# A change to a kernel

A Trainium2 kernel in Tile. Each change is traced through the code before it is run; then its result is given, and at the end why.

## The inputs

From the reference program:

~~~python
D_MODEL = 1024
BATCH = 1
SEQ = 128
DEPTH = 1
DEC_BATCH = 1
DEC_SEQ = 1024
PAST_LEN = 256
GRID_W = 64
N_HEADS_A = 4
HEAD_K = 128
HEAD_V = 128
D_A = N_HEADS_A * HEAD_V
CONV_K = 5
CHUNK = 64
N_GROUPS_B = 4
POOL_WINDOWS = (2, 4, 8, 16)
D_B = 512
GROUP_B = D_B // N_GROUPS_B
D_FF = 2816
N_MOD = 6
EPS = 1e-6
D_IN = 4 * D_A + 4 * N_HEADS_A + D_B + 2 * D_MODEL
kernel_name = "hybrid_deltanet_pool_diffusion_step"
_drawn_inputs = setup_inputs
def setup_inputs(seed: int = 0) -> dict:
    key = jax.random.key(seed)
    ks = jax.random.split(key, 24)
    f32 = jnp.float32
    def nrm(k, shape, scale):
        return jax.random.normal(k, shape, f32) * scale
    dt = jnp.exp(jax.random.uniform(ks[14], (DEPTH, 2, N_HEADS_A), f32, math.log(1e-3), math.log(1e-1)))
    return {
        'x_prompt': nrm(ks[0], (BATCH, SEQ, D_MODEL), 1.0),
        'x_sample': nrm(ks[1], (DEC_BATCH, DEC_SEQ, D_MODEL), 1.0),
        'state_delta': nrm(ks[2], (DEC_BATCH, DEPTH, 2, N_HEADS_A, HEAD_K, HEAD_V), HEAD_K ** -0.5),
        'c': nrm(ks[3], (DEC_BATCH, D_MODEL), 1.0),
        'c_ctx': nrm(ks[4], (D_MODEL,), 1.0),
        'w_mod': nrm(ks[5], (DEPTH, D_MODEL, N_MOD * D_MODEL), 0.5 * D_MODEL ** -0.5),
        'b_mod': nrm(ks[6], (DEPTH, N_MOD * D_MODEL), 0.01),
        'g_pre_mix': 1.0 + nrm(ks[7], (DEPTH, D_MODEL), 0.02),
        'g_post_mix': 1.0 + nrm(ks[8], (DEPTH, D_MODEL), 0.02),
        'g_pre_ffn': 1.0 + nrm(ks[9], (DEPTH, D_MODEL), 0.02),
        'g_post_ffn': 1.0 + nrm(ks[10], (DEPTH, D_MODEL), 0.02),
        'w_in': nrm(ks[11], (DEPTH, D_MODEL, D_IN), D_MODEL ** -0.5),
        'conv_w': nrm(ks[12], (DEPTH, CONV_K, 3 * D_A), CONV_K ** -0.5),
        'a_log': jnp.log(jax.random.uniform(ks[13], (DEPTH, 2, N_HEADS_A), f32, 1.0, 16.0)),
        'dt_bias': dt + jnp.log(-jnp.expm1(-dt)),
        'g_onorm': 1.0 + nrm(ks[15], (DEPTH, HEAD_V), 0.02),
        'w_a_proj': nrm(ks[16], (DEPTH, D_A, D_MODEL), D_A ** -0.5),
        'w_pool': nrm(ks[17], (DEPTH, N_GROUPS_B, GROUP_B, GROUP_B), GROUP_B ** -0.5),
        'pool_scale': 1.0 + nrm(ks[18], (DEPTH, D_B), 0.02),
        'w_b_proj': nrm(ks[19], (DEPTH, D_B, D_MODEL), D_B ** -0.5),
        'w_o': nrm(ks[20], (DEPTH, D_MODEL, D_MODEL), D_MODEL ** -0.5),
        'w_up': nrm(ks[21], (DEPTH, D_MODEL, 2 * D_FF), D_MODEL ** -0.5),
        'w_down': nrm(ks[22], (DEPTH, D_FF, D_MODEL), D_FF ** -0.5),
    }
def setup_inputs(seed=0):
    import zlib
    import numpy as np
    out = dict(_drawn_inputs(seed))
    spreads = {}
    factors = {'state_delta': 5.954,
     'b_mod': 2.935,
     'g_post_mix': 8.0,
     'g_pre_ffn': 22.248,
     'g_post_ffn': 32.565,
     'g_onorm': 37.376,
     'pool_scale': 25.844}
    for name, (base, spread) in spreads.items():
        noise = np.random.default_rng([zlib.crc32(name.encode()), seed]).standard_normal(out[name].shape)
        drawn = base * np.exp(spread * noise) if base else spread * noise
        out[name] = __import__('jax').numpy.asarray(drawn.astype(out[name].dtype))
    for name, factor in factors.items():
        out[name] = (out[name] * factor).astype(out[name].dtype)
    return out
~~~

## The kernel

This version passes the check below. Parts that the changes do not touch are left out, as marked.

~~~python
from collections import deque
from contextlib import ExitStack
import numpy as np
import concourse.bass as bass
import concourse.tile as tile
from concourse import mybir
from concourse._compat import with_exitstack
F32 = mybir.dt.float32
F32R = mybir.dt.float32r
AF = mybir.ActivationFunctionType
ALU = mybir.AluOpType
PSUM = bass.MemoryType.PSUM
DRAM = bass.MemoryType.DRAM
P = 128
D = 1024
T_CTX = 128
T_LAT = 1024
T = T_CTX + T_LAT
NT = T // P
CH = 384
NCH = T // CH
H = 4
NFF = 22
GRID_W = 64
GRID_H = T_LAT // GRID_W
WINDOWS = (2, 4, 8, 16)
SL = 1160
EPS = 1e-6
SCALE = 128.0 ** -0.5
F_TR, F_GK, F_D1, F_SUB, F_D2, F_M, F_S1, F_S2, F_S3 = 500, 500, 5500, 850, 5500, 1000, 300, 600, 400
OFF_QKV, OFF_Z, OFF_AB, OFF_U, OFF_GA, OFF_GB = 0, 1536, 2048, 2064, 2576, 3600
C_ID, C_SU, C_SL, C_NU, C_NL, C_SEL = [P * i for i in range(6)]
NCONST = C_SEL + 2
C_U, C_L, C_ONE = 0, P, 2 * P
def tokpos(t):
    return t if t < T_CTX else t + 2
# ... lines 37 to 46 left out
    sums = np.concatenate([u, lo, np.ones((P, P), np.float32)], axis=1)
    rc = np.zeros((4, T), np.float32)
    def counts(n, w):
        t = np.arange(n)
        return np.clip(t + w - w // 2, 0, n) - np.clip(t - w // 2, 0, n)
# ... lines 52 to 62 left out
def hybrid_layer(ctx: ExitStack, tc: tile.TileContext, ins, outs, dbg=None):
    nc = tc.nc
    PE, DVE, ACT, POOL, SP = nc.tensor, nc.vector, nc.scalar, nc.gpsimd, nc.sync
    I = ins
    y_ctx, y_lat, new_state = outs
    const = ctx.enter_context(tc.tile_pool(name="const", bufs=1))
    slots = ctx.enter_context(tc.tile_pool(name="slots", bufs=33))
    wts = ctx.enter_context(tc.tile_pool(name="wts", bufs=2))
    tmp = ctx.enter_context(tc.tile_pool(name="tmp", bufs=4))
    ps = ctx.enter_context(tc.tile_pool(name="ps", bufs=3, space=PSUM))
    dram = ctx.enter_context(tc.tile_pool(name="dram", bufs=1, space=DRAM))
    uid = [0]
    def slot(dtype=F32, name="s"):
        uid[0] += 1
        return slots.tile([P, SL], dtype, tag="s", name=f"{name}{uid[0]}")
    def small(shape, tag, bufs=4, dtype=F32):
        uid[0] += 1
        return tmp.tile(shape, dtype, tag=tag, bufs=bufs, name=f"{tag}{uid[0]}")
    def psd(name="d"):
        uid[0] += 1
        return ps.tile([P, 512], F32, tag="d", bufs=5, name=f"{name}{uid[0]}")
    def psg(name="g"):
        uid[0] += 1
        return ps.tile([P, 512], F32, tag="g", bufs=3, name=f"{name}{uid[0]}")
    def v3(ap, a, b, o=0):
        return ap[:, o:o + a * b].rearrange("p (a b) -> p a b", b=b)
    def bc_mid(ap, n):
        return ap.rearrange("p (o n) -> p o n", o=1).to_broadcast([ap.shape[0], n, ap.shape[1]])
    def bc_last(ap, n):
        return ap.rearrange("p (n o) -> p n o", o=1).to_broadcast([ap.shape[0], ap.shape[1], n])
# ... lines 93 to 96 left out
    def w_load():
# ... lines 98 to 102 left out
        t = wts.tile([P, 1024], F32, tag="raw", bufs=2, name=f"wraw{i}")
# ... lines 104 to 109 left out
        SP.dma_start(out=v, in_=src)
        wraw[i] = (t, n)
    def w_split():
# ... lines 113 to 119 left out
        hi = wts.tile([P, 1024], F32R, tag="hi", bufs=2, name=f"whi{i}")
        lo = wts.tile([P, 1024], F32R, tag="lo", bufs=2, name=f"wlo{i}")
# ... lines 122 to 124 left out
    def w_get():
        i = wstate["used"]
        while wstate["split"] <= i:
            w_split()
        wstate["used"] += 1
        return wsplit.pop(i)
    def w_ahead():
        while wstate["split"] <= wstate["used"] and wstate["split"] < len(wq):
            w_split()
        while wstate["raw"] < wstate["split"] + 2 and wstate["raw"] < len(wq):
            w_load()
    def split(src, hi, lo):
        ACT.activation(out=hi, in_=src, func=AF.Copy)
        DVE.tensor_tensor(out=lo, in0=src, in1=hi.bitcast(F32), op=ALU.subtract)
# ... lines 139 to 158 left out
        DVE.reciprocal(out=r, in_=s)
        DVE.tensor_tensor(out=a, in0=r, in1=r, op=ALU.mult)
        DVE.tensor_tensor(out=a, in0=a, in1=x, op=ALU.mult)
        DVE.tensor_scalar(out=a, in0=a, scalar1=-0.5, scalar2=1.5, op0=ALU.mult, op1=ALU.add)
        DVE.tensor_tensor(out=y, in0=r, in1=a, op=ALU.mult)
# ... lines 164 to 168 left out
    def rstd_cols(ss, n):
        x = small([P, 16], "rsx", 2)[:, 0:n]
        DVE.tensor_scalar(out=x, in0=ss, scalar1=1.0 / D, scalar2=EPS, op0=ALU.mult, op1=ALU.add)
        return sqrt_cols(x, n, True)
    def sumsq(src, acc):
        j = slot(name="junk")
        n = src.shape[-1]
        ACT.activation(out=j[:, 0:n], in_=src, func=AF.Square, accum_out=acc)
    def dump(name, src):
        if dbg is not None and name in dbg:
            SP.dma_start(out=dbg[name], in_=src)
    with tc.manual_schedule():
        cst = const.tile([P, NCONST], F32, name="cst")
        ident = cst[:, C_ID:C_ID + P]
        SP.dma_start(out=cst, in_=I["consts"])
        vrs = slot(name="vrow")
        vrow, crw, crow, csil = vrs[:, 0:P], vrs[0:60, P:2 * P], vrs[0:16, 2 * P:3 * P], vrs[0:16, 3 * P:4 * P]
        SP.dma_start(out=crow[0:8], in_=I["c_ctx"].rearrange("(k p) -> k p", p=P))
        SP.dma_start(out=crow[8:16], in_=I["c"][0].rearrange("(k p) -> k p", p=P))
        r = 0
        vpos = {}
        def vload(name, src):
            nonlocal r
            n = src.shape[0]
            SP.dma_start(out=vrow[r:r + n], in_=src)
            vpos[name] = r
            r += n
        mod_src = I["w_mod"][0]
        def mod_load(v, n):
            tiles = []
            for kp in range(4):
                t = slot(name="wm")
                c0 = v * D + n * 512
                SP.dma_start(out=t[:, 0:D].rearrange("p (k n) -> p k n", k=2),
                             in_=mod_src[2 * kp * P:(2 * kp + 2) * P, c0:c0 + 512].rearrange("(k p) n -> p k n", p=P))
                tiles.append(t)
            return tiles
        def x_src(t):
            return I["x_prompt"][0] if t == 0 else I["x_sample"][0][(t - 1) * P:t * P]
        def x_load(c):
            out = []
            for t in range(3 * c, 3 * c + 3):
                x = slot(name="x")
                SP.dma_start(out=x[:, 0:D], in_=x_src(t))
                out.append(x)
            return out
        wm_t = []
        def wm_load():
            s, v, kk = len(wm_t) // 4, 1 - len(wm_t) // 2 % 2, len(wm_t) % 2
            t = slot(name="wm")
            c0 = v * D + s * 256
            SP.dma_start(out=t[:, 0:D].rearrange("p (k n) -> p k n", k=4),
                         in_=mod_src[kk * 512:(kk + 1) * 512, c0:c0 + 256].rearrange("(k p) n -> p k n", p=P))
            wm_t.append(t)
        xt = [x_load(0), x_load(1)]
        for _ in range(4):
# ... lines 225 to 231 left out
        SP.dma_start(out=crw, in_=I["conv_w"][0].rearrange("t (m p) -> (t m) p", p=P))
# ... lines 233 to 238 left out
        def wcol(src, off, nk, n=P):
            wq.append((src[:, :, off:off + n], (P, nk, n)))
        GORD = (3, 2, 1, 0)
        gates = [(kind, m) for m in range(8) for kind in "ba"]
        GATES = (gates[0:3], gates[3:6], gates[6:10], gates[10:16])
# ... lines 244 to 264 left out
        PH = 2
        NPH = NFF // PH
# ... lines 267 to 276 left out
        for _ in range(3):
# ... lines 278 to 282 left out
        cT = const.tile([P, 8, 32], F32, name="cT")
        POOL.memset(cT, 0.0)
        DVE.tensor_copy(out=cT[:, :, 0:2], in_=pt[:, 0:16].rearrange("p (c k) -> p k c", c=2))
        vcol = const.tile([P, nvec], F32, name="vcol")
        ccol = const.tile([P, 60], F32, name="ccol")
        sc1b = const.tile([P, 8], F32, name="sc1b")
        def vectors():
            pt = psd("vt")
            PE.transpose(pt[:, 0:nvec], vrow[0:nvec], ident[0:nvec, 0:nvec])
            ACT.copy(out=vcol, in_=pt[:, 0:nvec])
            PE.transpose(pt[:, P:P + 60], crw, ident[0:60, 0:60])
            ACT.copy(out=ccol, in_=pt[:, P:P + 60])
            b = vpos["b_mod"] + 8
            DVE.tensor_scalar(out=sc1b, in0=vcol[:, b:b + 8], scalar1=1.0, scalar2=None, op0=ALU.add)
        pad = [const.tile([P, 1158], F32, name=f"pad{i}") for i in range(2)]
# ... lines 298 to 302 left out
        def vc(name, i):
            return vcol[:, vpos[name] + i:vpos[name] + i + 1]
        def mod_half(part, n, tiles):
            if True:
                pm = psd("mod")
                for k in range(8):
                    g = 32 * (k % 4)
                    PE.matmul(pm[g:g + 32, :], cT[:, k, :], tiles[k // 2][:, (k % 2) * 512:(k % 2 + 1) * 512],
                              start=(k < 4), stop=(k >= 4), tile_position=(0, g))
                DVE.tensor_copy(out=part[:, n * 512:(n + 1) * 512], in_=pm)
        def mod_cols(v, part, out):
            pm = psd("modc")
            for k in range(8):
                PE.matmul(pm[:, 2 * k:2 * k + 2], part[:, k * P:(k + 1) * P], cst[:, C_SEL:C_SEL + 2],
                          start=True, stop=True)
            b = vcol[:, vpos["b_mod"] + 8 * v:vpos["b_mod"] + 8 * v + 8]
            DVE.tensor_tensor(out=out, in0=pm[:, 0:16].rearrange("p (k c) -> p c k", c=2),
                              in1=bc_mid(b, 2), op=ALU.add)
        grow_d = dram.tile([4, D], F32, name="grow_d")
        def mod_rows(v, part, g_name, slot_i):
            ga, gb = slot(name="gra")[0:2, 0:D], slot(name="grb")[0:2, 0:D]
            SP.dma_start(out=ga, in_=I["b_mod"][0:1, v * D:(v + 1) * D].to_broadcast([2, D]))
            SP.dma_start(out=gb, in_=I[g_name].to_broadcast([2, D]))
            for n in range(2):
                pm = psd("modr")
                PE.matmul(pm[0:2, :], cst[:, C_SEL:C_SEL + 2], part[:, n * 512:(n + 1) * 512], start=True, stop=True)
                cs = slice(n * 512, (n + 1) * 512)
                DVE.tensor_tensor(out=ga[:, cs], in0=pm[0:2, :], in1=ga[:, cs], op=ALU.add)
                DVE.tensor_tensor(out=ga[:, cs], in0=ga[:, cs], in1=gb[:, cs], op=ALU.mult)
            SP.dma_start(out=grow_d[2 * slot_i:2 * slot_i + 2, :], in_=ga)
        A1 = const.tile([P, 2, 8], F32, name="A1")
        B1 = const.tile([P, 2, 8], F32, name="B1")
        A2 = const.tile([P, 2, 8], F32, name="A2")
        B2 = const.tile([P, 2, 8], F32, name="B2")
        def make_A(A, gname):
            g = vcol[:, vpos[gname]:vpos[gname] + 8]
            DVE.tensor_scalar(out=A, in0=A, scalar1=1.0, scalar2=None, op0=ALU.add)
            DVE.tensor_tensor(out=A, in0=A, in1=bc_mid(g, 2), op=ALU.mult)
        stat = const.tile([P, 6, 16], F32, name="stat")
        def x_norm(c):
            for i in range(3):
                sumsq(xt[c][i][:, 0:D], stat[:, 0, 3 * c + i:3 * c + i + 1])
            rs = rstd_cols(stat[:, 0, 3 * c:3 * c + 3], 3)
            for i in range(3):
                DVE.tensor_scalar(out=xt[c][i][:, 0:D], in0=xt[c][i][:, 0:D], scalar1=rs[:, i:i + 1], scalar2=None,
                                  op0=ALU.mult)
# ... lines 349 to 374 left out
        def norm_tile(c, xs, A, B, k, hi, lo):
            pt = psd("xT")
            for i in range(3):
                PE.transpose(pt[:, i * P:(i + 1) * P], xs[i][:, k * P:(k + 1) * P], ident)
            for a, b, cond in ([(0, P, 0), (P, CH, 1)] if c == 0 else [(0, CH, 1)]):
                split_scaled(pt[:, a:b], A[:, cond, k:k + 1], B[:, cond, k:k + 1], hi[:, a:b], lo[:, a:b])
        def norm_steps(c, xs, A, B, dst):
            for k in range(8):
                norm_tile(c, xs, A, B, k, *dst(k))
                yield
        bg = deque()
        def flush_bg():
            while bg:
                bg.popleft()()
        def gemm(nk, act, evac, m=P, w=None, chunks=range(NCH)):
            hi, lo = w or w_get()
            for c in chunks:
                pt = psg()
                o = pt[0:m, 0:CH]
                for k in range(nk):
                    a_hi, a_lo = act(k, c)
                    wh, wl = hi[:, k * m:(k + 1) * m], lo[:, k * m:(k + 1) * m]
                    PE.matmul(o, wh, a_hi, start=(k == 0), stop=False)
                    PE.matmul(o, wh, a_lo, start=False, stop=False)
                    PE.matmul(o, wl, a_hi, start=False, stop=(k == nk - 1))
                    if c == 0 and k == 1 and w is None:
                        w_ahead()
                    if bg:
                        bg.popleft()()
                    yield 490
                evac(c, o)
        def h_at(k, c):
            return h_hi[k][:, c * CH:(c + 1) * CH], h_lo[k][:, c * CH:(c + 1) * CH]
        def conv_task(dst, m):
            pb = pad[pad_i[0] % 2]
            pad_i[0] += 1
            def evac(c, o):
                if c == 0:
                    ACT.copy(out=pb[:, 2:130], in_=o[:, 0:128])
                    ACT.copy(out=pb[:, 132:388], in_=o[:, 128:384])
                else:
                    ACT.copy(out=pb[:, 4 + c * CH:4 + (c + 1) * CH], in_=o)
            yield from gemm(8, h_at, evac)
            w = [ccol[:, t * 12 + m:t * 12 + m + 1] for t in range(5)]
            n = 1154
            ACT.activation(out=dst[:, 0:n], in_=pb[:, 0:n], func=AF.Copy, scale=w[0])
            def tap(t):
                DVE.scalar_tensor_tensor(out=dst[:, 0:n], in0=pb[:, t:t + n], scalar=w[t], in1=dst[:, 0:n],
                                         op0=ALU.mult, op1=ALU.add)
            def tap_pool(t):
                x = slot(name="tap")
                POOL.tensor_scalar(out=x[:, 0:n], in0=pb[:, t:t + n], scalar1=w[t], scalar2=None, op0=ALU.mult)
                POOL.tensor_tensor(out=dst[:, 0:n], in0=dst[:, 0:n], in1=x[:, 0:n], op=ALU.add)
            for t in range(1, 5):
                bg.append(lambda t=t: (tap_pool if m < 4 and m else tap)(t))
            bg.append(lambda: silus.append(dst) if m < 4 and m else
                      ACT.activation(out=dst[:, 0:n], in_=dst[:, 0:n], func=AF.Silu))
        silus = []
        def silu_pending():
            while silus:
                t = silus.pop()
                ACT.activation(out=t[:, 0:1154], in_=t[:, 0:1154], func=AF.Silu)
# ... lines 437 to 453 left out
        def pool_group(g, u, eng, queue):
            w = WINDOWS[g]
            p = w // 2
            def q(f, **kw):
                queue.append(lambda: getattr(eng, f)(**kw))
            rcb = slot(name="rc")
            s = slot(name="plS")
            t0 = slot(name="plA")
            t1 = slot(name="plB")
            SP.dma_start(out=rcb[:, 0:T], in_=I["rc"][g:g + 1].to_broadcast([P, T]))
            def pads(v, lo, hi):
                queue.append(lambda: eng.memset(lo, 0.0))
                queue.append(lambda: eng.memset(hi, 0.0))
            pads(t0, t0[:, 0:p], t0[:, p + T_CTX:p + T_CTX + p])
            q("tensor_copy", out=t0[:, p:p + T_CTX], in_=u[:, 0:T_CTX])
            window_sum(q, t0, t1, T_CTX, w, lambda t, a, b: t[:, a:b], s[:, 0:T_CTX])
            LW = GRID_W + w
            for half in range(2):
                nr = GRID_H // 2
                a0 = T_CTX + half * nr * GRID_W
                va, vb = v3(t0, nr, LW), v3(t1, nr, LW)
                pads(va, va[:, :, 0:p], va[:, :, p + GRID_W:LW])
                q("tensor_copy", out=va[:, :, p:p + GRID_W], in_=v3(u, nr, GRID_W, a0))
                window_sum(q, va, vb, GRID_W, w, lambda t, a, b: t[:, :, a:b], v3(s, nr, GRID_W, a0))
            LH = GRID_H + w
            grid = v3(s, GRID_H, GRID_W, T_CTX)
            for half in range(2):
                ncol = GRID_W // 2
                va, vb = v3(t0, LH, ncol), v3(t1, LH, ncol)
                cs = slice(half * ncol, (half + 1) * ncol)
                pads(va, va[:, 0:p], va[:, p + GRID_H:LH])
                q("tensor_copy", out=va[:, p:p + GRID_H, :], in_=grid[:, :, cs])
                window_sum(q, va, vb, GRID_H, w, lambda t, a, b: t[:, a:b, :], grid[:, :, cs])
            q("tensor_tensor", out=s[:, 0:T], in0=s[:, 0:T], in1=rcb[:, 0:T], op=ALU.mult)
            q("tensor_tensor", out=s[:, 0:T], in0=s[:, 0:T], in1=u[:, 0:T], op=ALU.subtract)
            d_raw[g] = s
            if eng is DVE:
                queue.append(lambda: pool_split(g))
        def pool_split(g):
            s = d_raw.pop(g)
            hi, lo = slot(F32R, "dh"), slot(F32R, "dl")
            split(s[:, 0:T], hi[:, 0:T], lo[:, 0:T])
            d_act[g] = (hi, lo)
        def u_task(g, early=None):
            u = slot(name="u")
            def evac(c, o):
                ACT.copy(out=u[:, c * CH:(c + 1) * CH], in_=o)
            if early is None:
                yield from gemm(8, h_at, evac)
            else:
                w, acc = early
                for c, o in enumerate(acc):
                    evac(c, o)
                w_ahead()
                if len(acc) < NCH:
                    yield from gemm(8, h_at, evac, w=w, chunks=range(len(acc), NCH))
            if g == 3:
                now = deque()
                pool_group(g, u, POOL, now)
                while now:
                    now.popleft()()
            else:
                pool_group(g, u, DVE, bg)
        abt = []
        def ab_task():
            abt.append(slot(name="ab"))
            abs_ = abt[0][0:16]
            def evac(c, o):
                ACT.copy(out=abs_[:, c * CH:(c + 1) * CH], in_=o)
            yield from gemm(8, h_at, evac, m=16)
        gcol = {}
        gc_d = dram.tile([72, P], F32, name="gc_d")
        def gate_prep(fill):
            pt = psd("abT")
            abs_ = abt.pop()[0:16]
            for c in range(NT):
                PE.transpose(pt[:, c * 16:(c + 1) * 16], abs_[:, c * P:(c + 1) * P], ident[0:16, 0:16])
            dtb = const.tile([P, 8], F32, name="dtb")
            alg = const.tile([P, 8], F32, name="alg")
            SP.dma_start(out=dtb, in_=I["dt_bias"].rearrange("o d h -> o (d h)").to_broadcast([P, 8]))
            SP.dma_start(out=alg, in_=I["a_log"].rearrange("o d h -> o (d h)").to_broadcast([P, 8]))
            ab = pt[:, 0:144].rearrange("p (c j) -> p j c", j=16)
            def col(name):
                t = const.tile([P, 72], F32, name=name)
                gcol[name] = t
                return t
            def w3(t):
                return t.rearrange("p (j c) -> p j c", c=NT)
            xa, ax, e, s2, q, t1 = (slot(name="gp") for _ in range(6))
            xa, ax, e, s2, q, t1 = (t[:, 0:72] for t in (xa, ax, e, s2, q, t1))
            beta = col("beta")
            fill(1500)
            DVE.tensor_tensor(out=w3(xa), in0=ab[:, 0:8, :], in1=bc_last(dtb, NT), op=ALU.add)
            ACT.activation(out=w3(beta), in_=ab[:, 8:16, :], func=AF.Sigmoid)
            DVE.scalar_tensor_tensor(out=ax, in0=xa, scalar=-1.0, in1=xa, op0=ALU.mult, op1=ALU.max)
            ACT.activation(out=e, in_=ax, func=AF.Exp, scale=-1.0)
            DVE.tensor_scalar(out=t1, in0=e, scalar1=2.0, scalar2=None, op0=ALU.add)
            DVE.reciprocal(out=q, in_=t1)
            DVE.tensor_tensor(out=t1, in0=q, in1=e, op=ALU.mult)
            DVE.tensor_tensor(out=s2, in0=t1, in1=t1, op=ALU.mult)
            n_terms = 9
            DVE.tensor_scalar(out=q, in0=s2, scalar1=1.0 / (2 * n_terms + 1), scalar2=None, op0=ALU.mult)
            for i in range(n_terms - 1, 0, -1):
                DVE.scalar_tensor_tensor(out=q, in0=q, scalar=1.0 / (2 * i + 1), in1=s2, op0=ALU.add, op1=ALU.mult)
            DVE.scalar_tensor_tensor(out=q, in0=q, scalar=1.0, in1=t1, op0=ALU.add, op1=ALU.mult)
            DVE.tensor_scalar(out=xa, in0=xa, scalar1=0.0, scalar2=None, op0=ALU.max)
            DVE.scalar_tensor_tensor(out=q, in0=q, scalar=2.0, in1=xa, op0=ALU.mult, op1=ALU.add)
            ACT.activation(out=alg, in_=alg, func=AF.Exp)
            DVE.tensor_scalar(out=alg, in0=alg, scalar1=-1.0, scalar2=None, op0=ALU.mult)
            DVE.tensor_tensor(out=w3(q), in0=w3(q), in1=bc_last(alg, NT), op=ALU.mult)
            fill(4000)
            pc = psd("gc")
            sums = slot(name="sums")
            SP.dma_start(out=sums[:, 0:3 * P], in_=I["sums"])
            PE.matmul(pc[:, 0:36], sums[:, C_U:C_U + P], q[:, 0:36], start=True, stop=True)
            PE.matmul(pc[:, 36:72], sums[:, C_L:C_L + P], q[:, 36:72], start=True, stop=True)
            PE.matmul(pc[:, 72:144], sums[:, C_ONE:C_ONE + P], q, start=True, stop=True)
            gc = col("gc")
            DVE.tensor_copy(out=gc, in_=pc[:, 0:72])
            DVE.tensor_tensor(out=t1, in0=pc[:, 72:144], in1=gc, op=ALU.subtract)
            ACT.activation(out=col("egc"), in_=gc, func=AF.Exp)
            ACT.activation(out=col("edl"), in_=t1, func=AF.Exp)
            ACT.activation(out=col("egl"), in_=pc[:, 72:144], func=AF.Exp)
            DVE.tensor_scalar(out=col("negc"), in0=gcol["egc"], scalar1=-1.0, scalar2=None, op0=ALU.mult)
            fill(1500)
            pr = psd("gcT")
            PE.transpose(pr[0:72, 0:P], gc, ident)
            gr = slot(name="gr")
            DVE.tensor_copy(out=gr[0:72, 0:P], in_=pr[0:72, 0:P])
            SP.dma_start(out=gc_d, in_=gr[0:72, 0:P])
        ya_hi, ya_lo = [None] * 4, [None] * 4
        def ya_load(k):
            s = slot(name="yr")
            SP.dma_start(out=s[:, 0:T], in_=ya_d[k])
            ya_hi[k], ya_lo[k] = slot(F32R, "yah"), slot(F32R, "yal")
            bg.append(lambda: split(s[:, 0:T], ya_hi[k][:, 0:T], ya_lo[k][:, 0:T]))
        sw_d = dram.tile([2, NT, 4, 32, 32], F32, name="sw_d")
        sx_d = dram.tile([2, NT, 4, 32, 32], F32, name="sx_d")
        ya_d = dram.tile([H, P, T], F32, name="ya_d")
        mb_d = dram.tile([8, P, T], F32, name="mb_d")
        sg_d = dram.tile([8, P, T], F32, name="sg_d")
        xn_d = dram.tile([T, D], F32, name="xn_d")
        D_next = {}
        def decay(h):
            out = []
            for d in range(2):
                t = slot(name="D")
                o = (d * 4 + h) * NT
                SP.dma_start(
                    out=v3(t, NT, P),
                    in_=gc_d[o:o + NT].rearrange("(o c) n -> o c n", o=1).to_broadcast([P, NT, P]),
                )
                cm = C_NU if d == 0 else C_NL
                POOL.tensor_tensor(out=v3(t, NT, P), in0=v3(t, NT, P), in1=bc_last(gcol["gc"][:, o:o + NT], P),
                                   op=ALU.subtract)
                POOL.tensor_tensor(out=v3(t, NT, P), in0=v3(t, NT, P), in1=bc_mid(cst[:, cm:cm + P], NT), op=ALU.add)
                out.append(t)
            D_next[h] = out
        def decay_exp(h, d):
            t = D_next[h][d]
            ACT.activation(out=t[:, 0:T], in_=t[:, 0:T], func=AF.Exp)
        def delta_head(h, qC, kC, vC, fill, prev_final):
            def tk(t, c):
                o = tokpos(c * P)
                return t[:, o:o + P]
            def gcs(name, d, c=None):
                o = (d * 4 + h) * NT
                return gcol[name][:, o:o + NT] if c is None else gcol[name][:, o + c:o + c + 1]
# ... lines 622 to 625 left out
            IN = D_next[h]
# ... lines 627 to 629 left out
            for c in range(NT):
# ... lines 631 to 639 left out
                ACT.activation(out=j2, in_=pt[:, 2 * P:3 * P], func=AF.Square, accum_out=ssq[:, c:c + 1])
                fill(F_TR)
            if h == 0:
                for d in range(2):
# ... lines 644 to 661 left out
            W = [slot(name="W") for _ in range(2)]
            for c in range(NT):
                pt = psd("gk")
                PE.matmul(pt[:, 0:P], tk(kC, c), tk(kC, c), start=True, stop=True)
                PE.matmul(pt[:, P:2 * P], tk(kC, c), tk(qC, c), start=True, stop=True)
                fill(F_GK)
                cs = slice(c * P, (c + 1) * P)
                for d in range(2):
# ... lines 670 to 674 left out
            WD = slot(name="WD")
# ... lines 676 to 682 left out
            WB, XB = slot(name="WB"), slot(name="XB")
# ... lines 684 to 688 left out
            POOL.tensor_tensor(out=v3(vT, NT, P), in0=v3(vT, NT, P), in1=bc_last(nk, P), op=ALU.mult)
            next(prev_final, None)
            fill(F_D1)
            wb = WB[0:72, 0:1024].rearrange("p (r s) -> p r s", s=32)
            xb = XB[0:72, 0:1024].rearrange("p (r c) -> p r c", c=32)
            tt = WD
            for s in range(31):
# ... lines 696 to 699 left out
                DVE.tensor_tensor(out=xb[:, s + 1:32, 0:m], in0=xb[:, s + 1:32, 0:m], in1=o, op=ALU.add)
                fill(F_SUB)
            SP.dma_start(out=sx_d.rearrange("d c b r s -> (d c b) (r s)"), in_=XB[0:72, 0:1024])
            X = [slot(name="X") for _ in range(2)]
# ... lines 704 to 707 left out
            XT = v3(XT64, NT, 64)
            POOL.memset(XT64[:, 0:NT * 64], 0.0)
            XS = slot(name="XS")
            XDv = [v3(XS, NT, 32, d * NT * 32) for d in range(2)]
            XTbv, QTv = v3(XS, NT, 32, 2 * NT * 32), v3(XS, NT, 32, 3 * NT * 32)
            next(prev_final, None)
            for d in range(2):
                SP.dma_start(out=XDv[d], in_=sx_d[d].rearrange("c b r s -> (b r) c s"))
# ... lines 716 to 718 left out
            for b in range(2):
                bs = slice(32 * b, 32 * b + 32)
                SP.dma_start(out=XT[bs, :, bs], in_=sx_d[0, :, b].rearrange("c r s -> r c s"))
            fill(F_D2)
            DVE.transpose(out=XTbv, in_=XDv[1])
            for b in range(4):
                bs = slice(32 * b, 32 * b + 32)
                DVE.transpose(out=Xv[0][bs, :, bs], in_=XDv[0][bs])
            for b in range(2):
                bs = slice(32 * b, 32 * b + 32)
                b2 = slice(64 + 32 * b, 96 + 32 * b)
                ACT.copy(out=XT[b2, :, bs], in_=XTbv[b2])
            fill(1000)
            l1a = psd("l1a")
            lv = v3(l1a, NT, 32)
            for c in range(NT):
                for p_, q_ in ((0, 1), (2, 3)):
# ... lines 736 to 738 left out
                    PE.matmul(lv[qq, c], Wv[0][pp, c, qq], XDv[0][pp, c], start=True, stop=True,
                              tile_position=(32 * p_, 32 * q_))
            fill(500)
            DVE.tensor_copy(out=QTv, in_=lv)
            fill(600)
# ... lines 744 to 767 left out
            for c0, c1 in parts:
# ... lines 769 to 774 left out
                DVE.tensor_copy(out=Q2v[:, c0:c1], in_=l2[:, 0:c1 - c0])
                fill(800)
            for c0, c1 in parts:
                l2 = v3(psd("l2b"), 8, 64)
# ... lines 779 to 784 left out
                DVE.tensor_copy(out=Xv[0][lo_, c0:c1, hi_], in_=l2[lo_, 0:c1 - c0])
                fill(800)
            if h == 0:
                for d in range(2):
# ... lines 789 to 798 left out
            S = [None, None]
# ... lines 800 to 802 left out
            sso = small([P, 16], "sso", 2)
            late = []
            def late_o():
                while late:
                    late.pop(0)()
            def update_o(d, c, p4, p5):
                o = oa[:, c * P:(c + 1) * P]
# ... lines 810 to 824 left out
            def step(cf, cb):
# ... lines 826 to 828 left out
                def half(t, d):
                    return t[:, d * P:(d + 1) * P]
                p4 = None
                if not first:
# ... lines 833 to 840 left out
                    for d in range(2):
                        PE.matmul(half(p4, d), tk(qC, cc[d]), S[d], start=True, stop=True)
                    fill(F_S1)
                else:
                    r = [vT[:, 0:P]] * 2
# ... lines 846 to 856 left out
                for d in range(2):
                    c = cc[d]
                    v1[d] = small([P, P], "v1", 3)
                    ACT.activation(out=v1[d], in_=half(p2, d), func=AF.Copy, scale=bp[d][:, c:c + 1])
                fill(F_S2)
                if not last:
                    p3 = psd("p3")
# ... lines 864 to 880 left out
                for d in range(2):
                    late.append(lambda d=d, c=cc[d], a=half(p4, d) if p4 is not None else None, b=half(p5, d):
                                update_o(d, c, a, b))
                fill(F_S3)
            step(0, 0)
            if h + 1 < H:
# ... lines 887 to 898 left out
            def final():
# ... lines 900 to 910 left out
                for c in range(NCH):
# ... lines 912 to 917 left out
                    if h == H - 1:
                        cs = slice(c * CH, (c + 1) * CH)
                        split(ya[:, cs], ya_hi[h][:, cs], ya_lo[h][:, cs])
                    fill(500)
                if h < H - 1:
                    SP.dma_start(out=ya_d[h], in_=ya[:, 0:T])
                dump(f"ya{h}", ya[:, 0:T])
            return final()
        def run(g):
            for _ in g:
                pass
        qkvC = {}
        zC = {}
        def qkv_tasks(h):
            ts = [slot(name="qkv") for _ in range(3)]
            qkvC[h] = ts
            for j in range(3):
                yield from conv_task(ts[j], j * 4 + h)
        def z_task(h):
            z = slot(name="z")
            zC[h] = z
            def evac(c, o):
                ACT.activation(out=z[:, c * CH:(c + 1) * CH], in_=o, func=AF.Silu)
            yield from gemm(8, h_at, evac)
        def pool_proj():
            while len(d_act) < 3:
                bg.popleft()()
            hi, lo = w_get()
            w_ahead()
            pool_split(3)
            for g in (2, 1, 0, 3):
                yh, yl = slot(F32R, "ybh"), slot(F32R, "ybl")
                yb_hi[g], yb_lo[g] = yh, yl
                dh, dl = d_act.pop(g)
                for c in range(NCH):
                    cs = slice(c * CH, (c + 1) * CH)
                    pt = psg()
                    wh, wl = hi[:, g * P:(g + 1) * P], lo[:, g * P:(g + 1) * P]
                    PE.matmul(pt[:, 0:CH], wh, dh[:, cs], start=True, stop=False)
                    PE.matmul(pt[:, 0:CH], wh, dl[:, cs], start=False, stop=False)
                    PE.matmul(pt[:, 0:CH], wl, dh[:, cs], start=False, stop=True)
                    split_scaled(pt[:, 0:CH], vc("pool_scale", g), None, yh[:, cs], yl[:, cs])
                    yield 490
        def yb_at(k, c):
            return yb_hi[k][:, c * CH:(c + 1) * CH], yb_lo[k][:, c * CH:(c + 1) * CH]
        def yb_task(m):
            t = slot(name="sg")
            def evac(c, o):
                ACT.copy(out=t[:, c * CH:(c + 1) * CH], in_=o)
            yield from gemm(4, yb_at, evac)
            SP.dma_start(out=mb_d[m], in_=t[:, 0:T])
        def gb_task(m):
            t = slot(name="sg")
            SP.dma_start(out=t[:, 0:T], in_=mb_d[m])
            def evac(c, o):
                cs = slice(c * CH, (c + 1) * CH)
                ACT.activation(out=o, in_=o, func=AF.Sigmoid)
                DVE.tensor_tensor(out=t[:, cs], in0=o, in1=t[:, cs], op=ALU.mult)
            yield from gemm(8, h_at, evac)
            SP.dma_start(out=mb_d[m], in_=t[:, 0:T])
            dump(f"mb{m}", t[:, 0:T])
        def ga_task(m):
            s = slot(name="sga")
            def evac(c, o):
                ACT.activation(out=s[:, c * CH:(c + 1) * CH], in_=o, func=AF.Sigmoid)
            yield from gemm(8, h_at, evac)
            SP.dma_start(out=sg_d[m], in_=s[:, 0:T])
        def mod_tasks():
            for i, v in enumerate((2, 4, 3, 5)):
                part = slot(name="part")
                for n in range(2):
                    tiles = mod_load(v, n)
                    yield from yb_task(2 * i + n)
                    mod_half(part, n, tiles)
                    yield 1900
                if v == 2:
                    mod_rows(2, part, "g_post_mix", 0)
                elif v == 4:
                    mod_cols(4, part, A2)
                    make_A(A2, "g_pre_ffn")
                elif v == 3:
                    mod_cols(3, part, B2)
                else:
                    mod_rows(5, part, "g_post_ffn", 1)
                yield 2500
        def mark(name):
            done.add(name)
            return
            yield
        done = set()
        def gemm_stream():
            for i, g in enumerate(GORD):
                yield from u_task(g, early[i] if i < 2 else None)
            yield from ab_task()
            yield from mark("ab")
            yield from qkv_tasks(0)
            yield from pool_proj()
            yield from mod_tasks()
            yield from mark("gb")
            for h in range(H):
                if h + 1 < H:
                    yield from qkv_tasks(h + 1)
                    yield from mark(f"qkv{h + 1}")
                yield from z_task(h)
                yield from mark(f"z{h}")
                for kind, m in GATES[h]:
                    yield from (ga_task if kind == "a" else gb_task)(m)
            yield from mark("end")
        stream = gemm_stream()
        debt = [0.0]
        stopped = [None]
        def fill(ns):
            debt[0] += ns
            while debt[0] > 0 and "end" not in done:
                if stopped[0] in done:
                    debt[0] = 0.0
                    return
                x = next(stream, None)
                if x is None:
                    break
                debt[0] -= x
        def until(name):
            while name not in done:
                next(stream, None)
        early = []
        def norm_k(k, c):
            norm_tile(c, xt[c], A1, B1, k, *h_at(k, c))
        def early_mm(k, c, tiles=slice(0, 2)):
            a_hi, a_lo = h_at(k, c)
            for (hi, lo), acc in early[tiles]:
                if c < len(acc):
                    wh, wl = hi[:, k * P:(k + 1) * P], lo[:, k * P:(k + 1) * P]
                    PE.matmul(acc[c], wh, a_hi, start=(k == 0), stop=False)
                    PE.matmul(acc[c], wh, a_lo, start=False, stop=False)
                    PE.matmul(acc[c], wl, a_hi, start=False, stop=(k == 7))
# ... lines 1053 to 1055 left out
        mod = mod_slice(0)
        next(mod)
        next(mod)
        for k in range(2):
            for c in range(2):
                norm_k(k, c)
        early.append((w_get(), [psg()[:, 0:CH] for _ in range(3)]))
        for c in range(2):
            early_mm(0, c)
        x_norm(2)
        for k in range(2):
            norm_k(k, 2)
        early.append((w_get(), [psd()[:, 0:CH] for _ in range(2)]))
        early_mm(0, 2)
        for c in range(2):
            early_mm(0, c, slice(1, 2))
        for k in range(2, 8):
            if k % 2 == 0:
                mod = mod_slice(k // 2)
                next(mod)
                early_mm(k - 1, 0)
                next(mod)
            for c in range(NCH):
                norm_k(k, c)
                if k % 2 or c:
                    early_mm(k - 1, c)
        for c in range(NCH):
            early_mm(7, c)
        xt = None
        until("ab")
        gate_prep(fill)
        until("gb")
        decay(0)
        lo_eng[0] = POOL
        yb_hi = yb_lo = None
        final = iter(())
        for h in range(H):
            if h:
                until(f"qkv{h}")
            flush_bg()
            silu_pending()
            final = delta_head(h, *qkvC.pop(h), fill, final)
            if h + 1 < H:
                until(f"z{h}")
        until("z3")
        next(final)
        until("end")
        def ya_at(k, c):
            return ya_hi[k][:, c * CH:(c + 1) * CH], ya_lo[k][:, c * CH:(c + 1) * CH]
# ... lines 1105 to 1107 left out
        def pa_load(m):
            if m < 8:
                mb_t[m], sg_t[m] = slot(name="mbl"), slot(name="sgl")
                SP.dma_start(out=mb_t[m][:, 0:T], in_=mb_d[m])
                SP.dma_start(out=sg_t[m][:, 0:T], in_=sg_d[m])
        def pa_task(m):
            mb, sg = mb_t.pop(m), sg_t.pop(m)
            def evac(c, o):
                cs = slice(c * CH, (c + 1) * CH)
                ks = slice((m % 3) * CH, (m % 3 + 1) * CH)
                if m % 3 == 0:
                    mh[c][m // 3], ml[c][m // 3] = slot(F32R, "mh"), slot(F32R, "ml")
                DVE.tensor_tensor(out=sg[:, cs], in0=o, in1=sg[:, cs], op=ALU.mult)
                POOL.tensor_tensor(out=mb[:, cs], in0=sg[:, cs], in1=mb[:, cs], op=ALU.add)
                later.append(lambda: split(mb[:, cs], mh[c][m // 3][:, ks], ml[c][m // 3][:, ks]))
                if len(later) > 2:
                    later.popleft()()
            yield from gemm(4, ya_at, evac)
        lo_eng[0] = DVE
        later = deque()
        pa_load(0)
        pa_load(1)
        next(final, None)
        flush_bg()
        for m in range(8):
            pa_load(m + 2)
# ... lines 1134 to 1197 left out
            def dst(k):
                cs = slice((k % 3) * CH, (k % 3 + 1) * CH)
                return h2h[c][k // 3][:, cs], h2l[c][k // 3][:, cs]
            for _ in norm_steps(c, og, A2, B2, dst):
                yield 800
        def weave(main, other):
            for t in other:
                while t > 0:
                    x = next(main, None)
                    if x is None:
                        break
                    t -= x
            for _ in main:
                pass
        run(o_gemm(0))
        weave(o_gemm(1), o_norm(0))
        weave(o_gemm(2), o_norm(1))
        def h2_at(k, c):
            cs = slice((k % 3) * CH, (k % 3 + 1) * CH)
            return h2h[c][k // 3][:, cs], h2l[c][k // 3][:, cs]
        acc_t = [None] * NT
        def up_tile(ff):
            sg = slot(name="sgu")
            fh, fl = slot(F32R, "fh"), slot(F32R, "fl")
            ff.append((fh, fl))
            def evac1(c, o):
                ACT.activation(out=sg[:, c * CH:(c + 1) * CH], in_=o, func=AF.Silu)
            def evac2(c, o):
                cs = slice(c * CH, (c + 1) * CH)
                DVE.tensor_tensor(out=sg[:, cs], in0=o, in1=sg[:, cs], op=ALU.mult)
                ACT.activation(out=fh[:, cs], in_=sg[:, cs], func=AF.Copy)
                POOL.tensor_tensor(out=fl[:, cs], in0=sg[:, cs], in1=fh[:, cs].bitcast(F32), op=ALU.subtract)
            return evac1, evac2
        def ffn_up(ff, late=None):
            for j in range(PH):
                e1, e2 = up_tile(ff)
                if late and j == 0:
                    wg, wu = w_get(), w_get()
                    yield from gemm(8, h2_at, e1, w=wg, chunks=(0, 1))
                    yield from gemm(8, h2_at, e2, w=wu, chunks=(0, 1))
                    late()
                    yield from gemm(8, h2_at, e1, w=wg, chunks=(2,))
                    w_ahead()
                    yield from gemm(8, h2_at, e2, w=wu, chunks=(2,))
                else:
                    yield from gemm(8, h2_at, e1)
                    yield from gemm(8, h2_at, e2)
        def down(t, n, ff, wd):
            ns = slice(n * 512, (n + 1) * 512)
            pt = psd("dn")
            for j in range(PH):
                fh, fl = (x[:, t * P:(t + 1) * P] for x in ff[j])
                wh, wl = wd[0][:, j * 512:(j + 1) * 512], wd[1][:, j * 512:(j + 1) * 512]
                PE.matmul(pt, fh, wh, start=(j == 0), stop=False)
                PE.matmul(pt, fh, wl, start=False, stop=False)
                PE.matmul(pt, fl, wh, start=False, stop=(j == PH - 1))
            if acc_t[t] is None:
                acc_t[t] = slot(name="acc")
            if n not in acc_seen[t]:
                acc_seen[t].add(n)
                DVE.tensor_copy(out=acc_t[t][:, ns], in_=pt)
            else:
                DVE.tensor_tensor(out=acc_t[t][:, ns], in0=pt, in1=acc_t[t][:, ns], op=ALU.add)
# ... lines 1261 to 1263 left out
        def fin_load(t):
            fin_x[t] = slot(name="xn")
            SP.dma_start(out=fin_x[t][:, 0:D], in_=xn_d[t * P:(t + 1) * P])
        def fin_rs(g):
            r = rstd_cols(stat[:, 3, g[0]:g[-1] + 1], len(g))
            for i, t in enumerate(g):
                fin_r[t] = r[:, i:i + 1]
        def fin_out(t, eng, parts=1):
            a, xr = acc_t[t], fin_x.pop(t)
            dst = y_ctx[0] if t == 0 else y_lat[0][(t - 1) * P:t * P]
            for i in range(parts):
                cs = slice(i * D // parts, (i + 1) * D // parts)
                DVE.scalar_tensor_tensor(out=a[:, cs], in0=a[:, cs], scalar=fin_r[t],
                                         in1=G2[0 if t == 0 else 1][:, cs], op0=ALU.mult, op1=ALU.mult)
                eng.tensor_tensor(out=a[:, cs], in0=a[:, cs], in1=xr[:, cs], op=ALU.add)
                SP.dma_start(out=dst[:, cs], in_=a[:, cs])
        last_norm = o_norm(NCH - 1)
        lo_eng[0] = DVE
        for ph in range(NPH):
            ff = []
            if ph == 0:
                weave(ffn_up(ff, lambda: run(last_norm)), last_norm)
                lo_eng[0] = POOL
                G1 = None
# ... lines 1288 to 1320 left out
_INS = ["x_prompt", "x_sample", "state_delta", "c", "c_ctx", "w_mod", "b_mod", "g_pre_mix", "g_post_mix", "g_pre_ffn",
        "g_post_ffn", "w_in", "conv_w", "a_log", "dt_bias", "g_onorm", "w_a_proj", "w_pool", "pool_scale", "w_b_proj",
        "w_o", "w_up", "w_down"]
_OUTS = [((1, 128, 1024), "float32"), ((1, 1024, 1024), "float32"), ((1, 1, 2, 4, 128, 128), "float32")]
def kernel(**inputs):
# ... lines 1326 to 1331 left out
    for name, a in data.items():
        arrays[f"in_{name}_dram"] = a
        ins[name] = nc.dram_tensor(f"in_{name}_dram", a.shape, mybir.dt.from_np(a.dtype), kind="ExternalInput").ap()
    for i, (shape, dtype) in enumerate(_OUTS):
        dt = mybir.dt.from_np(np.dtype(dtype))
        outs.append(nc.dram_tensor(f"out_{i}_dram", shape, dt, kind="ExternalOutput").ap())
# ... lines 1338 to 1342 left out
~~~

## The check

Each version is built for the chip and then run in the instruction-level simulator with its race detector on. The run must end, and the outputs must be finite and agree with the reference within bounds. A version can fail by a data race, a semaphore race, a deadlock, NaN or inf, wrong values, a read of memory that it has not written, or a refusal by the build. The simulator fills memory that was never written with NaN and refuses most reads of bytes that still belong to an earlier tile. Tile gives a tile its slot at its first write; tiles of one tag take their slots in the order in which the code first writes them, while other ready work may be reordered; a deadlock over slots is found when the kernel is built.

## Change 1, to the kernel above

~~~diff
--- before.py
+++ after.py
@@ -539,8 +539,9 @@
                 return t
             def w3(t):
                 return t.rearrange("p (j c) -> p j c", c=NT)
-            xa, ax, e, s2, q, t1 = (slot(name="gp") for _ in range(6))
-            xa, ax, e, s2, q, t1 = (t[:, 0:72] for t in (xa, ax, e, s2, q, t1))
+            gp = slot(name="gp")
+            xa, ax, e, s2, q, t1 = (gp[:, 72 * i:72 * i + 72] for i in range(6))
+            sums, gr = gp[:, 432:432 + 3 * P], gp[0:72, 816:816 + P]
             beta = col("beta")
             fill(1500)
             DVE.tensor_tensor(out=w3(xa), in0=ab[:, 0:8, :], in1=bc_last(dtb, NT), op=ALU.add)
@@ -563,8 +564,7 @@
             DVE.tensor_tensor(out=w3(q), in0=w3(q), in1=bc_last(alg, NT), op=ALU.mult)
             fill(4000)
             pc = psd("gc")
-            sums = slot(name="sums")
-            SP.dma_start(out=sums[:, 0:3 * P], in_=I["sums"])
+            SP.dma_start(out=sums, in_=I["sums"])
             PE.matmul(pc[:, 0:36], sums[:, C_U:C_U + P], q[:, 0:36], start=True, stop=True)
             PE.matmul(pc[:, 36:72], sums[:, C_L:C_L + P], q[:, 36:72], start=True, stop=True)
             PE.matmul(pc[:, 72:144], sums[:, C_ONE:C_ONE + P], q, start=True, stop=True)
@@ -578,9 +578,8 @@
             fill(1500)
             pr = psd("gcT")
             PE.transpose(pr[0:72, 0:P], gc, ident)
-            gr = slot(name="gr")
-            DVE.tensor_copy(out=gr[0:72, 0:P], in_=pr[0:72, 0:P])
-            SP.dma_start(out=gc_d, in_=gr[0:72, 0:P])
+            DVE.tensor_copy(out=gr, in_=pr[0:72, 0:P])
+            SP.dma_start(out=gc_d, in_=gr)
         ya_hi, ya_lo = [None] * 4, [None] * 4
         def ya_load(k):
             s = slot(name="yr")
@@ -928,11 +927,11 @@
                 pass
         qkvC = {}
         zC = {}
-        def qkv_tasks(h):
+        def qkv_tasks(h, wrap=lambda t: t):
             ts = [slot(name="qkv") for _ in range(3)]
             qkvC[h] = ts
             for j in range(3):
-                yield from conv_task(ts[j], j * 4 + h)
+                yield from wrap(conv_task(ts[j], j * 4 + h))
         def z_task(h):
             z = slot(name="z")
             zC[h] = z
@@ -983,13 +982,14 @@
             yield from gemm(8, h_at, evac)
             SP.dma_start(out=sg_d[m], in_=s[:, 0:T])
         def mod_tasks():
-            for i, v in enumerate((2, 4, 3, 5)):
+            for v in (2, 4, 3, 5):
                 part = slot(name="part")
                 for n in range(2):
                     tiles = mod_load(v, n)
-                    yield from yb_task(2 * i + n)
+                    yield
                     mod_half(part, n, tiles)
-                    yield 1900
+                    if n == 0:
+                        yield
                 if v == 2:
                     mod_rows(2, part, "g_post_mix", 0)
                 elif v == 4:
@@ -999,21 +999,30 @@
                     mod_cols(3, part, B2)
                 else:
                     mod_rows(5, part, "g_post_ffn", 1)
-                yield 2500
+                yield
+        mods = mod_tasks()
+        def with_mod(task):
+            next(mods)
+            yield from task
+            next(mods)
+            yield 3000
         def mark(name):
             done.add(name)
             return
             yield
         done = set()
         def gemm_stream():
-            for i, g in enumerate(GORD):
-                yield from u_task(g, early[i] if i < 2 else None)
-            yield from ab_task()
-            yield from mark("ab")
-            yield from qkv_tasks(0)
+            yield from u_task(GORD[0], early[0])
+            yield from u_task(GORD[1], early[1])
+            for g in GORD[2:]:
+                yield from with_mod(u_task(g))
+            yield from with_mod(ab_task())
+            yield from qkv_tasks(0, with_mod)
+            yield from mark("qkv0")
             yield from pool_proj()
-            yield from mod_tasks()
-            yield from mark("gb")
+            for m in range(8):
+                yield from yb_task(m)
+            yield from mark("yb")
             for h in range(H):
                 if h + 1 < H:
                     yield from qkv_tasks(h + 1)
@@ -1082,10 +1091,14 @@
         for c in range(NCH):
             early_mm(7, c)
         xt = None
-        until("ab")
+        until("qkv0")
+        fill(9000)
         gate_prep(fill)
-        until("gb")
         decay(0)
+        fill(16000)
+        flush_bg()
+        silu_pending()
+        until("yb")
         lo_eng[0] = POOL
         yb_hi = yb_lo = None
         final = iter(())
@@ -1240,8 +1253,8 @@
                     w_ahead()
                     yield from gemm(8, h2_at, e2, w=wu, chunks=(2,))
                 else:
-                    yield from gemm(8, h2_at, e1)
-                    yield from gemm(8, h2_at, e2)
+                    yield from with_mod(gemm(8, h2_at, e1)) if late else gemm(8, h2_at, e1)
+                    yield from with_mod(gemm(8, h2_at, e2)) if late else gemm(8, h2_at, e2)
         def down(t, n, ff, wd):
             ns = slice(n * 512, (n + 1) * 512)
             pt = psd("dn")
~~~

### Trace

1. Hunks in order.
 - `gate_prep`: six `gp` slots, `sums` and `gr` become column ranges of one tag-`s` tile.
 - `qkv_tasks` gains `wrap`.
 - `mod_tasks` loses its `yb_task` calls and has bare yields; `mods` and `with_mod` are new.
 - `gemm_stream` is reordered, with marks `qkv0` and `yb` instead of `ab` and `gb`.
 - The main sequence moves `gate_prep`, `decay(0)`, `flush_bg` and `silu_pending` around `until("yb")`.
 - `ffn_up` wraps its `else` gemms in `with_mod` when `late` is set.

2. The merged tile. The six pieces take columns 0..432, `sums` 432..816, `gr` 816..944 on partitions 0..71. SL is 1160, so all fit and none overlap. `sums` is written by `SP.dma_start(out=sums, in_=I["sums"])` before the three matmuls, and `gr` by the DVE copy before its DMA. The highest sums read is C_ONE + P = 384 wide. Each of xa, ax, e, s2, q, t1 is written before its first read. All DVE pairs start at partition 0, so no cross-quadrant input pair arises.

3. Does `mods` run out, or stop in the wrong place? Per v: n=0 gives a yield after the load and one after `mod_half`; n=1 gives a yield after the load, then `mod_half`, the epilogue and the last `yield`. That is 4 yields per v and 16 in all. Each `with_mod` uses two, so eight are needed. Calls: u_task(1), u_task(0), ab, three convs = 6, completing v = 2, 4, 3. In phase 0 of the FFN, j=1 has two more, completing v = 5. The sixteenth `next` lands on the final `yield`, so there is no StopIteration. The None yields are swallowed by `next(mods)`; the stream itself yields only 490 and 3000, so `debt[0] -= x` stays numeric.

4. `yield from with_mod(gemm(8, h2_at, e1)) if late else gemm(8, h2_at, e1)` parses as yield from (A if late else B). Exactly one generator is used. `gemm` calls `w_get` at its first `next`, so weight order is gate then up, as before.

5. Weight queue order. The queue is built in left-out lines. Before: u ×4, ab, qkv0, pool, yb 0..7 (2*i+n), qkv1. After: u ×4, ab, qkv0, pool, `for m in range(8)` yb, qkv1. The sequence of `w_get` calls is identical.

6. Slots, 33 of tag `s`. The old code gives a calibration: h 16, qkv 3, yb 8, part 1, wm 4, sg 1 = 33 at n=1, which passed, with the old `tiles` still named in Python during the next load. So lifetimes follow accesses, not names.

7. Slots in the new u phase. `window_sum` is left out; log2(w) steps give queues near 33, 28 and 23 for g = 2, 1, 0.
 - End of u_task(1): h 16, s of g3 1, g2 five (u, rc, s, two temporaries), u1 and rc1 2, wm 4, part 1 = 29.
 - End of u_task(0): h 16, s3 1, d2 pair 2, g1 five, u0 and rc0 2, part 1, wm 4 = 31. `mod_rows` follows with ga and gb after wm is done: 29.
 - ab: h 16, s3 1, d2 and d1 4, g0 four, ab 1, wm 4, then part 1 = 31.

8. First conv, with its load: 16 + 1 + 4 + 4 + ab 1 + part 1 + wm 4 = 31. Would dst make 34 with a longer queue? dst adds one, giving 32 at most even if g0 were still in progress; with about 84 queued operations against 24 × 4 = 96 pops, g0 is finished, so the count is 16 + 1 + 6 + 1 + 1 + 4 + 1 = 30. The third conv ends at 16 + 1 + 6 + 1 + 1 + 4 + 3 = 32. Convs of h = 0 have m = 0, 4, 8, so `m < 4 and m` is false and no `tap` slot appears.

9. `pool_proj` now runs with ab alive: 16 + 3 + 1 + d 8 + one yb pair 2 = 30, and each later g frees a pair as it takes one. The yb phase: 16 + 3 + 8, gp 1, D 2, sg 1 = 31 at most. Every reuse waits only on earlier code, so the slot cycle suspected here has no room to form.

10. Pads. Could conv j+2 overwrite a pad before the queued taps of conv j are issued? From u through qkv0 `bg` pops come only from gemm steps, and the gemm order there is unchanged; `mod_half` neither pops nor appends. Conv 0 leaves five entries, which conv 1's 24 steps drain before conv 2 writes pad 0.

11. Gates and decay. `until("qkv0")` runs on to the first `pool_proj` yield, after `ab_task` filled `abt`. `gate_prep` pops it then. `decay(0)` reads `gc_d` and `gcol["gc"]`, both written inside `gate_prep`. Fills total 32000 against about 12*490 + 96*490 = 52920 of work, and `until("yb")` finishes the remainder before `yb_hi = yb_lo = None`. The first step past the mark belongs to `qkv_tasks(1)`, which does not use yb. `flush_bg` issues the h = 0 taps and silus before `delta_head`, as the loop also does.

12. PSUM. `pt` of `abT` is held over a fill, but that fill runs `pool_proj` and yb, which use `psg` only, so the other four `d` banks stay free. `mod_half` starts each 32-partition quadrant with k<4 and closes with k>=4. The Trainium skill (PSUM page) says `has_written` is cleared per bank and quadrant, so the four open groups do not disturb each other. No other matmul enters that bank in between.

13. mods operands. `cT`, `cst` and `vcol` are const tiles, written before the stream; `vcol` already served `b_mod` for the first layer modulation. A2, B2 and grow_d rows 0:2 are produced well before `o_norm`.

14. FFN mod: h2 18, ff 4, sg 1, part 1, wm 4 = 28 before any acc tile exists, which is inside 33. `mod_rows(5, ..., 1)` writes grow_d rows 2:4 at the end of phase 0's up part. Who reads them? G2 is used in `fin_out`, at the end; its load is in left-out lines. `weave` drains `ffn_up` before `G1 = None`, so a G2 load after that point sees written rows. A load ahead of phase 0 would read unwritten DRAM; no printed line shows one.

15. Marks `ab` and `gb` vanish. Printed uses were the two `until` calls, both replaced. Left-out lines of `delta_head` cannot be checked.

16. Forecast: the printed lines show no fault. The riskiest access is the late grow_d rows 2:4, closed in print by `weave` exhausting `ffn_up` in phase 0 before `fin_out`; the slot peak of about 32 is the next risk and stays under 33. The version is expected to pass.

Verdict before the run: it passes the check (chance of passing: 86 in 100).

### Result

The version passed the check.

## Why change 1 passed

A near version deadlocked:

~~~text
DeadlockException: Deadlock detected!
Tile wm280_1818 (needed by I-1819, InstDMACopy from kernel.py::202) is waiting for a slot of tag 's' of pool 'slots' (bufs=33); all of that tag's slots are held by gp273_1760, gp274_1761, hh19_144, hh20_145, hh21_146, hh22_147, hh23_148, hh24_149, hh25_150, hh26_151, hl27_152, hl28_153, hl29_154, hl30_155, hl31_156, hl32_157, hl33_158, hl34_159, part260_1694, qkv194_1217, qkv195_1218, qkv196_1219, wm277_1812, wm278_1814, wm279_1816, ybh228_1590, ybh236_1616, ybh244_1642, ybh252_1668, ybl229_1591, ybl237_1617, ybl245_1643, ybl253_1669.
If the tiles on a line above must be live at the same time, raise bufs= for their tag or give some of them another tag.
[cut]
~~~

From that version to this one:

~~~diff
--- before.py
+++ after.py
@@ -540,6 +540,7 @@
             def w3(t):
                 return t.rearrange("p (j c) -> p j c", c=NT)
-            xa, ax, e, s2, q, t1 = (slot(name="gp") for _ in range(6))
-            xa, ax, e, s2, q, t1 = (t[:, 0:72] for t in (xa, ax, e, s2, q, t1))
+            gp = slot(name="gp")
+            xa, ax, e, s2, q, t1 = (gp[:, 72 * i:72 * i + 72] for i in range(6))
+            sums, gr = gp[:, 432:432 + 3 * P], gp[0:72, 816:816 + P]
             beta = col("beta")
             fill(1500)
@@ -564,6 +565,5 @@
             fill(4000)
             pc = psd("gc")
-            sums = slot(name="sums")
-            SP.dma_start(out=sums[:, 0:3 * P], in_=I["sums"])
+            SP.dma_start(out=sums, in_=I["sums"])
             PE.matmul(pc[:, 0:36], sums[:, C_U:C_U + P], q[:, 0:36], start=True, stop=True)
             PE.matmul(pc[:, 36:72], sums[:, C_L:C_L + P], q[:, 36:72], start=True, stop=True)
@@ -579,7 +579,6 @@
             pr = psd("gcT")
             PE.transpose(pr[0:72, 0:P], gc, ident)
-            gr = slot(name="gr")
-            DVE.tensor_copy(out=gr[0:72, 0:P], in_=pr[0:72, 0:P])
-            SP.dma_start(out=gc_d, in_=gr[0:72, 0:P])
+            DVE.tensor_copy(out=gr, in_=pr[0:72, 0:P])
+            SP.dma_start(out=gc_d, in_=gr)
         ya_hi, ya_lo = [None] * 4, [None] * 4
         def ya_load(k):
@@ -1023,5 +1022,5 @@
             yield from pool_proj()
             for m in range(8):
-                yield from yb_task(m) if m > 1 else with_mod(yb_task(m))
+                yield from yb_task(m)
             yield from mark("yb")
             for h in range(H):
@@ -1255,6 +1254,6 @@
                     yield from gemm(8, h2_at, e2, w=wu, chunks=(2,))
                 else:
-                    yield from gemm(8, h2_at, e1)
-                    yield from gemm(8, h2_at, e2)
+                    yield from with_mod(gemm(8, h2_at, e1)) if late else gemm(8, h2_at, e1)
+                    yield from with_mod(gemm(8, h2_at, e2)) if late else gemm(8, h2_at, e2)
         def down(t, n, ff, wd):
             ns = slice(n * 512, (n + 1) * 512)
~~~

The easiest place to break was the 33 slots of tag `s` while the `yb` tiles fill up. The near version still ran `with_mod(yb_task(m))` for m = 0 and 1, with `gate_prep` holding its own slots. Its message lists 33 holders: 16 `hh`/`hl`, 3 `qkv`, 8 `ybh`/`ybl`, 1 `part`, 3 `wm` and 2 `gp`. The fourth `wm` tile of one `mod_load` found none free. The two `gp` tiles are likely `q` and `t1`, live across `fill(4000)`. Their last readers need `sums`, itself a new slot first written after the fill, so they cannot be released before `wm280`.

Two edits prevent this. `gp = slot(name="gp")` holds six vectors, `sums` and `gr` in one slot. The plain `yield from yb_task(m)` removes `part` and four `wm` from this phase, and the last modulation moves to `with_mod(gemm(8, h2_at, e1))` and its partner. The phase then peaks at 16 + 3 + 8 + 1 `gp` + 2 `D` + 1 `sg` = 31. Packing alone would give 16 + 3 + 8 + 1 `gp` + 1 `part` + 4 `wm` = 33 at `wm280`, with no slot to spare (not run). The rule, that a tile waits while every slot of its tag is held, comes from the message.

On a chip. No chip run of this version is shown, and a pass in the simulator leaves that open.

The trace in hindsight. The forecast was right. Step 9 decided it, with the `yb` phase at 31 of 33 slots; step 3, eight `with_mod` calls for 16 yields, showed that the moved modulation still completes. The sums of steps 6 to 9 and 14 recount as written. Two details are false, both harmless. Step 12 says that the fill across `abT` runs `pool_proj` and yb, but `fill(9000)` takes 19 steps, the 11 left of `pool_proj` and 8 of yb, so that fill runs yb alone. Step 11 says that `flush_bg` issues the h = 0 taps and silus, but those 8 yb steps pop the five entries that the last conv left, so `bg` is already empty there. The pass settles the slot doubts of steps 7, 8 and 14 for the build, and that the grow_d rows 2:4 are written before their reader. Steps 5, 7, 8, 14 and 15 leaned on left-out lines: the weight queue, `window_sum` (for the count of 84 queued operations), the G2 load, and the body of `delta_head`. The closing step ranked the grow_d rows above the slots, though the near run failed on slots.

To carry over. When background loads are moved into another phase of a slot pool, count the slots at each point where a filler can run, including small scratch tiles live across it and the one tile whose first write must come before they can be released.
